# A change to a kernel

A Trainium2 kernel in raw Bass. Each change is traced through the code before it is run; then its result is given, and at the end why.

## The inputs

From the reference program:

~~~python
D_MODEL = 1024
BATCH = 1
SEQ = 512
DEPTH = 2
HEAD_DIM = 64
ROPE_DIM = HEAD_DIM // 4
ROPE_THETA = 500000.0
Q_BLOCK = 128
LN_EPS = 1e-5
DIFF_HEADS = 4
NSA_HEADS = 8
NSA_KV_HEADS = 2
NSA_CMP_LEN = 32
NSA_CMP_STRIDE = 16
NSA_CMP_HIDDEN = 256
NSA_SEL_LEN = 64
NSA_TOPK = 8
NSA_WINDOW = 512
NSA_Q_BLOCK = 64
NSA_N_BRANCH = 3
NSA_BIG = 1e4
NEG = -1e30
FOX_HEADS = D_MODEL // HEAD_DIM
FOX_WIDTH = FOX_HEADS * HEAD_DIM
D_FF = 4 * D_MODEL
ALPHA = (2 * DEPTH) ** 0.25
BETA = (8 * DEPTH) ** -0.25
N_EVEN = (DEPTH + 1) // 2
N_ODD = DEPTH // 2
DIFF_QK = DIFF_HEADS * 2 * HEAD_DIM
DIFF_V = DIFF_HEADS * 2 * HEAD_DIM
NSA_Q = NSA_HEADS * HEAD_DIM
NSA_KV = NSA_KV_HEADS * HEAD_DIM
EVEN_SPLITS = (DIFF_QK, DIFF_QK, DIFF_V, NSA_Q, NSA_KV, NSA_KV, NSA_KV, NSA_KV, NSA_KV, NSA_KV, NSA_HEADS * NSA_N_BRANCH)
EVEN_COLS = sum(EVEN_SPLITS)
EVEN_MIX = DIFF_V + NSA_Q
ODD_SPLITS = (FOX_WIDTH, FOX_WIDTH, FOX_WIDTH, FOX_HEADS)
ODD_COLS = sum(ODD_SPLITS)
DEPTH_2 = 1
def setup_inputs(seed=0):
    out = dict(first_inputs(seed))
    for name, value in second_inputs(seed + 1).items():
        if name != "x":
            out[name + "_2"] = value
    return out
def setup_inputs(seed=0):
    import zlib
    import numpy as np
    out = dict(_drawn_inputs(seed))
    spreads = {}
    factors = {'diff_subln': 23.651,
     'nsa_pe': 30.325,
     'nsa_cmp_b1': 56.516,
     'ctx_2': 8.0,
     'c_ctx_2': 8.0,
     'b_ada_2': 4.245,
     'ssd_conv_b_2': 8.0,
     'ssd_dt_bias_2': 3.251,
     'ssd_d_2': 35.161,
     'ssd_norm_w_2': 4.602,
     'pool_scale_2': 8.0,
     'ln1_b_2': 2.776,
     'ffn_conv_b_2': 8.0,
     'ln2_b_2': 2.852,
     'nsa_cmp_w1': 2.95}
    for name, (base, spread) in spreads.items():
        noise = np.random.default_rng([zlib.crc32(name.encode()), seed]).standard_normal(out[name].shape)
        drawn = base * np.exp(spread * noise) if base else spread * noise
        out[name] = __import__('jax').numpy.asarray(drawn.astype(out[name].dtype))
    for name, factor in factors.items():
        out[name] = (out[name] * factor).astype(out[name].dtype)
    return out
~~~

## The kernel

This version passes the check below. Parts that the changes do not touch are left out, as marked.

~~~python
import math
from contextlib import ExitStack
import numpy as np
import concourse.bass as bass
from concourse import mybir
F32 = mybir.dt.float32
F32R = mybir.dt.float32r
ALU = mybir.AluOpType
ACT = mybir.ActivationFunctionType
AX = mybir.AxisListType
P = 128
D = 1024
S = 512
TT = S // P
KT = D // P
# ... lines 16 to 18 left out
ALPHA = 4.0 ** 0.25
LN_EPS = 1e-5
BIG = 2.0 ** 100
N_CMP = 31
# ... lines 23 to 25 left out
ALPHA_2 = 2.0 ** 0.25
EPS_2 = 1e-6
# ... lines 28 to 30 left out
def shape_constants():
    half = 8
# ... lines 33 to 65 left out
    at, where = 0, {}
# ... lines 67 to 72 left out
    scale = 1.0 / math.sqrt(S * HD)
# ... lines 74 to 79 left out
        heads[h, h * P:(h + 1) * P] = 1
# ... lines 81 to 92 stand in the diff
    where = A["where"]
    st = Stages()
    st.add("x0", tr=8)
    st.add("proj0", quarters=24, act=24)
    st.add("cmp", quarters=8, act=4)
# ... lines 98 to 126 stand in the diff
    SMALL_INPUTS = 5 * 16
# ... lines 128 to 140 left out
    with ctx:
        def sb(name, shape):
            return ctx.enter_context(nc.sbuf_tensor(name + "_sb", shape, F32))
        def pb(name):
            return ctx.enter_context(nc.psum_tensor(name, [P, 512], F32))
        def sem(name):
            return ctx.enter_context(nc.semaphore(name))
        X = sb("X", [P, TT, D])
        with ExitStack() as overlay:
            Hh, Hl, Wh, Wl, XTh, XTl = (overlay.enter_context(nc.sbuf_tensor(name, shape, F32R)) for name, shape in (
# ... lines 151 to 153 left out
        SC = sb("SC", [P, 2, TT, S])
        PT = sb("PT", [P, TT, S])
        qb = sb("qb", [P, 2, S])
        kb = sb("kb", [P, 2, S])
        XT = sb("XT", [P, KT, S])
        ring = sb("ring", [P, 2, 4096])
        raw = ring[:, 1, :].rearrange("p (s q n) -> p s q n", s=2, q=2)
        QT, KTT = wide[:, 0:8, :], wide[:, 8:16, :]
        V = wide[:, 16:24, :].rearrange("p (t h) n -> p t (h n)", t=TT)
        O = wide[:, 24:32, :].rearrange("p (t h) n -> p t (h n)", t=TT)
        table = sb("table", [P, A["table"].shape[1]])
        cols = sb("cols", [P, A["cols"].shape[1]])
# ... lines 166 to 172 stand in the diff
        og = sb("og", [P, TT, P])
        lamrow = og[:, 0:2, :].rearrange("p a (b n) -> p a b n", b=2)
        KS4 = sb("KS4", [P, 4, S])
        KSW = KS4[0:HD, :, :].rearrange("p (a b) n -> p a b n", a=2)
        lam = sb("lam", [P, 8])
        subln = sb("subln", [P, P])
# ... lines 179 to 199 left out
        PC = SC[:, 0, 0:2, :].rearrange("p a b -> p (a b)")[:, 0:8 * TT * N_CMP].rearrange("p (h t n) -> p h t n", h=8, t=TT)
# ... lines 201 to 203 left out
        G = [pb(f"G{i}") for i in range(4)]
        TR = [pb(f"TR{i}") for i in range(2)]
        OB = [pb(f"OB{i}") for i in range(2)]
# ... lines 207 to 212 left out
        BANKS = [G, [TR[0], TR[1], OB[1], OB[0]]]
# ... lines 214 to 217 left out
        quarters = sem("slab_quarters_used")
        act_out = sem("psum_emptied_by_scalar")
        dve_out = sem("psum_emptied_by_vector")
# ... lines 221 to 224 left out
        rope_dve = sem("rope_vector_steps")
# ... lines 226 to 231 stand in the diff
        xt_hi = sem("xt_high_parts")
        hid_hi = sem("hidden_high_parts")
        hid_steps = sem("hidden_float32")
        hidden = sem("hidden_low_parts")
# ... lines 236 to 283 left out
        def high_split(act, stage, n, i=0, first=False):
# ... lines 285 to 289 left out
        def low_split(eng, tt_, stage, n, i=0):
# ... lines 291 to 293 left out
        def n_quarters(stage):
            return sum(a + b for a, b in PARTS[stage])
# ... lines 296 to 305 left out
        ctok = tiles(20, 24).rearrange("p (t n) -> p t n", t=2)
        XW = wide[:, 20:24, :]
        Hn = O
# ... lines 309 to 311 left out
        gbc = KS4[:, :, :].rearrange("p a b -> p (a b)")
# ... lines 313 to 318 left out
        DT, DA = CR[:, 0:768], CR[:, 768:1536]
        PTF = PT[0:16, :, :].rearrange("p a b -> p (a b)")
        CF, RV = PTF[:, 0:768], PTF[:, 768:1536]
# ... lines 322 to 433 left out
        def tensor_second(pe, stage_start, slab_wait, mlp_products, out_products):
            mm_, tr_ = nc.tensor.matmul, nc.tensor.transpose
            def by_feature(stage, src, n_tiles, ready):
                base = st(stage, "tr")
                ready()
                for b in range(KT):
                    if base + b >= 2:
                        pe.wait_ge(tr_out, base + b - 1)
                    for t in range(n_tiles):
                        m = tr_(TR[b % 2][:, t * P:(t + 1) * P], src[:, t, b * P:(b + 1) * P], ident)
                    m.then_inc(tr_ready, 1)
            for q in range(4):
                pe.wait_ge(s_two, V2.of(f"dgb{4 * q + 3}"))
                pe.wait_ge(ln_dve, st("ln_ctx", "ln"))
# ... lines 448 to 455 stand in the diff
            slab_wait(s0)
            for k in range(KT):
                m = mm_(G[2][0:16, 0:CTX], lhsT=slab(s0)[:, k, 0:16], rhs=CT[:, k, :], start=(k == 0), stop=(k == KT - 1))
            P2.do("dtc", m)
            for k in range(KT):
                m = mm_(G[0][0:16, :], lhsT=slab(s0)[:, k, 0:16], rhs=XT[:, k, :], start=(k == 0), stop=(k == KT - 1))
            m.then_inc(quarters, 4)
            for n in range(16):
                if n % 4 == 0:
                    slab_wait(s0 + 1 + n // 4)
# ... lines 466 to 557 left out
            for h in range(8):
# ... lines 559 to 565 left out
                for t in range(TT):
                    T_ = slice(t * P, (t + 1) * P)
# ... lines 568 to 573 left out
            for b in range(4):
# ... lines 575 to 577 left out
                    m = tr_(TR[b % 2][:, t * P:(t + 1) * P], Y[:, t, b * P:(b + 1) * P], ident)
# ... lines 579 to 590 stand in the diff
                for b in range(KT):
                    act.wait_ge(tr_ready, base + b + 1)
                    ac(dst[:, b, :], TR[b % 2][:, 0:n_tiles * P], ACT.Identity, scale=modc[:, scale0 + b:scale0 + b + 1],
                       bias=modc[:, shift0 + b:shift0 + b + 1]).then_inc(tr_out, 1)
# ... lines 595 to 603 stand in the diff
            A2.do("dtc", ac(DT[:, S:S + CTX], G[2][0:16, 0:CTX], ACT.Identity, bias=col("dt_bias", 0, 16)))
            act.wait_ge(quarters, q0 + 4)
            A2.do("dtl", ac(DT[:, 0:S], G[0][0:16, :], ACT.Identity, bias=col("dt_bias", 0, 16)))
# ... lines 607 to 612 left out
            for m in range(9):
                if m < 8:
                    act.wait_ge(quarters, q0 + 4 + m + 1)
# ... lines 616 to 669 left out
            for h in range(8):
# ... lines 671 to 676 left out
                for j in range(TT):
                    if j:
                        m = ac(M[:, j, 0:j * P], G[2 * (h % 2) + 1][:, 0:j * P], ACT.Exp, bias=ncs[:, j, 8 + h:9 + h])
                    if j < 3:
                        m = ac(M[:, j, (j + 1) * P:S], G[2 * (h % 2)][:, (j + 1) * P:S], ACT.Exp, bias=ncs[:, j, h:h + 1])
# ... lines 682 to 685 left out
            A2.do("ss", ac(ys[:, 2, :, :], ys[:, 0, :, :], ACT.Sqrt))
# ... lines 687 to 694 stand in the diff
                if b >= 2:
                    act.wait_ge(tr_out, base + b - 1)
                for dst, sem_ in ((act_buf[b % 2], x_val), (XTh[:, b, :], xt_hi)):
                    ac(dst, TR[b % 2][:, :], ACT.Identity, scale=modc[:, 32 + b:33 + b], bias=modc[:, 24 + b:25 + b]).then_inc(sem_, 1)
            first_splits("ffn2")
            n, u, q, a0, h = 0, 0, st("ffn2", "quarters"), st("ffn2", "act"), st("ffn2", "hidden")
            Q = SPLIT0["ffn2"]
# ... lines 702 to 724 left out
            def high_hidden(i, e):
                act.wait_ge(hid_steps, i * 2 + (h + u // 2 + e + 1))
                ac(hidden_tile(Hh, i, e), SUMS[2 * (e % 2)].unsqueeze(1), ACT.Copy).then_inc(hid_hi, 1)
            act.wait_ge(s_twog, G2.of("padz"))
            for up, down in PARTS["ffn2"]:
# ... lines 730 to 735 left out
                for j in range(down):
# ... lines 737 to 744 stand in the diff
            dve.wait_ge(ada_moved, 16)
            for n, c in enumerate((8, 32, 56)):
# ... lines 747 to 753 left out
            V2.do("bdz", nc.vector.memset(bd[:, :, :], 0.0))
# ... lines 755 to 762 stand in the diff
                    if k == m:
# ... lines 764 to 897 left out
            def gated_residual(x, ps, g, at, alpha=ALPHA_2):
                dve.wait_ge(dve_out, at + (st("out2", "dve") - 1))
                tt(out=ogf, in0=ps, in1=g, op=ALU.mult).then_inc(res_steps, 1)
# ... lines 901 to 912 stand in the diff
                dve.wait_ge(xt_hi, 16 + b + 1)
                tt(out=XTl[:, b, :], in0=act_buf[b % 2], in1=XTh[:, b, :], op=ALU.subtract).then_inc(tr_out, 1)
            a0, q0, h0, u = st("ffn2", "act"), st("ffn2", "quarters"), st("ffn2", "hidden"), 0
# ... lines 916 to 933 left out
            def low_hidden(i, e):
                dve.wait_ge(hid_hi, i * 2 + (h0 + u // 2 + e + 1))
                tt(out=hidden_tile(Hl, i, e), in0=SUMS[2 * (e % 2)].unsqueeze(1), in1=hidden_tile(Hh, i, e), op=ALU.subtract).then_inc(hidden, 1)
            def four_tiles(i, first=False):
                for pair in range(2):
# ... lines 939 to 941 left out
                    taps(i, pair, range(2, 5))
# ... lines 943 to 948 stand in the diff
                with dve.Fori(1, up // 4) as i:
                    four_tiles(i)
# ... lines 951 to 962 stand in the diff
            sp.dma_start(table[:, :], A["table"]).then_inc(s_const, 16)
# ... lines 964 to 966 left out
            def slabs(first, last, q0):
                with sp.Fori(0, (last - first) // 2) as i:
                    for e in range(2):
                        s = first + e
                        sp.wait_ge(quarters, i * 8 + (q0 + 4 * e - 4))
# ... lines 972 to 1039 left out
            sp.wait_ge(ln_dve, st.total["ln"])
            sp.dma_start(out.rearrange("o (t p) d -> p (o t) d", p=P), X[:, :, :]).then_inc(s_out, 16)
            sp.wait_ge(s_out, 16)
        @block.gpsimd
        def _(gp):
# ... lines 1045 to 1047 left out
                         .rearrange("p o (a b d) -> p (o a) b d", a=2, b=2)).then_inc(s_small_in, 16)
            gp.dma_start(subln[:, :], A["diff_subln"].partition_broadcast(P).rearrange("p o d -> p (o d)")).then_inc(s_small_in, 16)
# ... lines 1050 to 1056 stand in the diff
            gp.wait_ge(s_const, CONSTS)
            for r, (g, *_) in enumerate(ROPED0):
# ... lines 1059 to 1065 left out
            for j in range(2):
                for g in range(2):
                    src = KTT[g * HD:(g + 1) * HD, 4 + j, :]
# ... lines 1069 to 1103 left out
        PTS = [XT[:, 0:4, :], XT[:, 4:8, :]]
        TRS = [TR[0], TR[1], G[2], G[3]]
# ... lines 1106 to 1245 left out
        def _(pe):
# ... lines 1247 to 1255 left out
            def transposes(stage, src, ready):
                base = st(stage, "tr")
                for t in range(TT):
                    ready(t)
                    for h in range(2):
                        n = base + 2 * t + h
                        if n >= 2:
                            pe.wait_ge(tr_out, n - 1)
                        for b in range(4):
                            c = (4 * h + b) * P
                            mm = nc.tensor.transpose(TR[h][:, b * P:(b + 1) * P], src[:, t, c:c + P], ident)
                        mm.then_inc(tr_ready, 1)
# ... lines 1268 to 1287 left out
            def mlp_products(stage, tr_stage, ada=None):
                stage_start(stage)
                pe.wait_ge(tr_out, st(tr_stage, "tr") + 8)
                Q, a, v, h = SPLIT0[stage], st(stage, "act"), st(stage, "dve"), st(stage, "hidden")
                per = 2 if stage == "ffn2" else 1
                for part, (up, down) in enumerate(PARTS[stage]):
                    if part:
                        pe.wait_ge(dve_out, v + 4)
                    with pe.Fori(0, up // 4) as i:
                        for m in range(4):
                            pe.wait_ge(w_lo, i * 4 + (Q + m + 1))
# ... lines 1299 to 1302 left out
                        if ada is not None:
                            ada_sums(ada + part, i)
                    Q, a = Q + up, a + up
                    if ada is not None:
# ... lines 1307 to 1313 stand in the diff
                            pe.wait_ge(act_out, a)
                        w = [x[:, (Q + j) % 4, :].rearrange("p (k c) -> p k c", k=2) for x in (Wh, Wl)]
                        for k in range(2):
                            n = 2 * (j // 2) + k
                            pe.wait_ge(hidden, h + n + 1)
                            for t in range(TT):
                                T_ = slice(t * P, (t + 1) * P)
                                for x, (lh, wx) in enumerate(((Hh, w[0]), (Hh, w[1]), (Hl, w[0]))):
# ... lines 1322 to 1327 stand in the diff
            pe.wait_ge(tr_out, 8)
            roped = {g: r for r, (g, *_) in enumerate(ROPED0)}
# ... lines 1330 to 1337 left out
            for g in range(24):
# ... lines 1339 to 1342 left out
                kind, cols_, _ = GROUPS0[g]
                for k in range(KT):
                    w = slab(g // 4)[:, k, cols_[0]:cols_[1]]
                    if kind == "F":
                        mm = nc.tensor.matmul(G[g % 4][:, :], lhsT=w, rhs=XT[:, k, :], start=(k == 0), stop=(k == KT - 1))
# ... lines 1348 to 1388 left out
            for h in range(8):
# ... lines 1390 to 1392 left out
                for t in range(TT):
                    mm = nc.tensor.transpose(TR[h % 2][0:N_CMP, t * P:(t + 1) * P], PC[:, h, t, 0:N_CMP], ident)
# ... lines 1395 to 1398 left out
                for t in range(TT):
                    mm = nc.tensor.matmul(OB[h % 2][:, t * HD:(t + 1) * HD], lhsT=PT[0:N_CMP, h % 2, t * P:(t + 1) * P],
                                          rhs=vcc[:, h // 4, :], start=True, stop=True)
                mm.then_inc(s_smallp, 1)
# ... lines 1403 to 1406 left out
            pe_attend(pe, "nsa", 2, 8, HD, lambda i, j: qb[:, j % 2, :], lambda i, j: KSW[:, j % 2, j // 4, :],
# ... lines 1408 to 1416 stand in the diff
            for g in range(25):
                if g % 4 == 0:
                    slab_wait(s0 + g // 4)
# ... lines 1420 to 1422 left out
                for k in range(KT):
                    if g < 16:
                        mm = nc.tensor.matmul(G[g % 4][:, :], lhsT=sl[:, k, (g % 4) * P:(g % 4 + 1) * P], rhs=XT[:, k, :],
                                              start=(k == 0), stop=(k == KT - 1))
                    elif g < 24:
                        t = g % 4
                        mm = nc.tensor.matmul(G[t][:, :], lhsT=XT[:, k, t * P:(t + 1) * P], rhs=sl[:, k, :],
                                              start=(k == 0), stop=(k == KT - 1))
                    else:
                        mm = nc.tensor.matmul(G[0][0:16, :], lhsT=sl[:, k, 0:16], rhs=XT[:, k, :],
                                              start=(k == 0), stop=(k == KT - 1))
                mm.then_inc(quarters, 4 if g == 24 else 1)
            pe.wait_ge(act_out, a0 + 25)
            pe.wait_ge(tr_out, st("x2", "tr") + 8)
            pe.wait_ge(crow_in, 80)
            pe_attend(pe, "fox", 8, 2, HD + 2, lambda i, j: qb[:, j % 2, :], lambda i, j: kb[:, j % 2, :],
# ... lines 1439 to 1445 stand in the diff
        def _(act):
            def copies(stage):
                base = st(stage, "tr")
                for n in range(8):
                    act.wait_ge(tr_ready, base + n + 1)
# ... lines 1451 to 1459 stand in the diff
            def split_copies(stage):
                base = st(stage, "tr")
                for n in range(8):
                    act.wait_ge(tr_ready, base + n + 1)
# ... lines 1464 to 1514 left out
            nc.scalar.activation(PC[:, :, :, :], PC[:, :, :, :], ACT.Exp, scale=-1.0).then_inc(s_smalla, 1)
# ... lines 1516 to 1523 left out
            act.wait_ge(s_small, SMALL["rms"])
# ... lines 1525 to 1535 stand in the diff
                act.wait_ge(quarters, q0 + (g + 1 if g < 24 else 28))
                if g < 8:
                    o, i_, sc_ = KTT[:, g, :], G[g % 4][:, :], 1.0
                elif g < 16:
# ... lines 1540 to 1542 left out
                else:
                    o, i_ = crow[:, 0, :], G[0][0:16, :]
                    nc.scalar.activation(o, i_, ACT.Identity, bias=cols[0:16, 4:5]).then_inc(act_out, 1)
                    continue
                nc.scalar.activation(o, i_, ACT.Copy, scale=sc_).then_inc(act_out, 1)
            act.wait_ge(s_small, SMALL["fabs"])
            nc.scalar.activation(crow[:, 2, :], crow[:, 1, :], ACT.Exp, scale=-1.0).then_inc(s_smalla, 1)
            act.wait_ge(s_smalla, SMALLA["fexp"])
# ... lines 1551 to 1562 stand in the diff
            def step(ins, wait=True):
                small[0] += 1
                ins.then_inc(s_small, 1)
                if wait:
# ... lines 1567 to 1579 stand in the diff
                        dve.wait_ge(ada_in[(k // 2) % 2], j * 32 + 16 * (8 * part + k // 4 + 1))
# ... lines 1581 to 1585 left out
                    else:
                        dve.wait_ge(ada_steps, j * 8 + (32 * part + k))
                        nc.vector.scalar_tensor_tensor(out=ogf, in0=w, scalar=c, in1=ogf, op0=ALU.mult, op1=ALU.add).then_inc(ada_steps, 1)
            def ada_move(part, j, less=0):
                dve.wait_ge(ada_cols, j + (4 * part + 1 - less))
                at = 48 + 4 * part if isinstance(j, int) and j - less == 3 else j * 4 + (12 * part - 4 * less)
                dst, bias = ((x[:, bass.ds(at + o, 4)] if not isinstance(at, int) else x[:, at + o:at + o + 4]) for x, o in ((modc, 0), (cols2, 16)))
                nc.vector.tensor_tensor(out=dst, in0=OB[0][:, 0:4], in1=bias, op=ALU.add).then_inc(ada_moved, 1)
            def xt_low(stage, done):
                for n in range(8):
                    dve.wait_ge(xt_hi, done + n + 1)
                    t, h = n // 2, n % 2
# ... lines 1598 to 1603 stand in the diff
                def four(part, i):
                    if not (isinstance(i, int) and i == 0):
                        ada_move(part, i, 1)
                    for m in range(4):
# ... lines 1608 to 1612 left out
                        at = bass.ds(i * 4 + m, 1) if not isinstance(i, int) else slice(4 * i + m, 4 * i + m + 1)
# ... lines 1614 to 1618 left out
                for part, (up, down) in enumerate(PARTS[stage]):
                    four(ada + part, 0)
                    with dve.Fori(1, 3) as i:
                        four(ada + part, i)
                    four(ada + part, 3)
                    n, u = n + up, u + up
                    ada_move(ada + part, 3)
                    for j in range(down):
# ... lines 1627 to 1671 stand in the diff
            step(nc.vector.tensor_reduce(lam[:, 0:2], lamrow[:, :, 0, :], AX.X, ALU.add))
            mark("lam")
            step(nc.vector.tensor_scalar(subln[:, :], subln[:, :], 1.0 - LAM_INIT, None, ALU.mult))
            for r, (g, *dst) in enumerate(ROPED0):
                which, idx = dst
# ... lines 1677 to 1790 left out
            mark("mixed0")
# ... lines 1792 to 1794 left out
            step(nc.vector.tensor_scalar(cc, cc, 1.0, None, ALU.add))
# ... lines 1796 to 1806 stand in the diff
            mark("fabs")
# ... lines 1808 to 1810 left out
            step(nc.vector.tensor_tensor(out=crow[:, 0, :], in0=crow[:, 0, :], in1=crow[:, 1, :], op=ALU.subtract))
            step(nc.vector.tensor_tensor_scan(out=crow[:, 1, :], data0=crow[:, 0, :], data1=crow[:, 0, :], initial=0.0,
                                              op0=ALU.add, op1=ALU.bypass))
# ... lines 1814 to 1825 stand in the diff
    out = []
# ... lines 1827 to 1842 left out
def kernel(**inputs):
# ... lines 1844 to 1850 left out
        up, down = up_chunks(a["mlp_w_up"][i]), down_chunks(a["mlp_w_down"][i], ((0, 16), (16, 32)))
# ... lines 1852 to 1867 left out
    down = down_chunks(a["ffn_w_down_2"][0], ((0, 12), (12, 22)))
# ... lines 1869 to 1897 left out
    A = {n: nc.dram_tensor(n, v.shape, F32, kind="ExternalInput").ap() for n, v in arrays.items()}
    A["where"] = where
    A["crow"] = nc.dram_tensor("forget_rows", (16, 2, S), F32, kind="Internal").ap()
# ... lines 1901 to 1904 left out
~~~

## The check

Each version is built for the chip and then run in the instruction-level simulator with its race detector on. The run must end, and the outputs must be finite and agree with the reference within bounds. A version can fail by a data race, a semaphore race, a deadlock, NaN or inf, wrong values, a read of memory that it has not written, or a refusal by the build. The simulator fills memory that was never written with NaN and refuses most reads of bytes that still belong to an earlier tile.

## Change 1, to the kernel above

~~~diff
--- before.py
+++ after.py
@@ -81,12 +81,15 @@
     return table, where, dft_len, dft_ch, heads
 class Stages:
     def __init__(self):
-        self.total, self.base, self.before = {}, {}, {}
+        self.total, self.base, self.before, self.own = {}, {}, {}, {}
     def add(self, stage, **counts):
         self.before[stage] = dict(self.total)
         for what, n in counts.items():
             self.base[stage, what] = self.total.get(what, 0)
+            self.own[stage, what] = n
             self.total[what] = self.total.get(what, 0) + n
+    def total_until(self, stage, what, rest):
+        return self.base[stage, what] + self.own[stage, what] - rest
     def __call__(self, stage, what):
         return self.base[stage, what]
 def build(nc, A, out, debug=None):
@@ -98,29 +101,44 @@
     st.add("diff", units=8, loads=2)
     st.add("nsa", units=16, loads=1)
     st.add("mixed0", tr=8)
-    st.add("out0", quarters=8, dve=8, ln=26, std=1)
+    st.add("out0", quarters=8, dve=8, ln=32, std=4)
     st.add("x1", tr=8)
-    st.add("mlp0", quarters=64, act=32, hidden=32, dve=16, ln=26, std=1)
+    st.add("mlp0", quarters=64, act=32, hidden=32, dve=16, ln=32, std=4)
     st.add("x2", tr=8)
     st.add("proj1", quarters=28, act=25)
     st.add("fox", units=16)
     st.add("mixed1", tr=8)
-    st.add("out1", quarters=8, dve=8, ln=26, std=1)
+    st.add("out1", quarters=8, dve=8, ln=32, std=4)
     st.add("x3", tr=8)
-    st.add("mlp1", quarters=64, act=32, hidden=32, dve=16, ln=26, std=1)
-    st.add("ln_ctx", ln=10, std=1)
+    st.add("mlp1", quarters=64, act=32, hidden=32, dve=16, ln=32, std=4)
+    st.add("ln_ctx", ln=12, std=2)
     st.add("x_ctx", tr=8)
-    st.add("ln_x", ln=18, std=1)
+    st.add("ln_x", ln=24, std=4)
     st.add("x4", tr=8)
     st.add("w_in", quarters=20)
     st.add("dft", quarters=4)
-    st.add("out2", quarters=8, dve=8, ln=26, std=1)
-    st.add("ln_ffn", ln=18, std=1)
+    st.add("out2", quarters=8, dve=8, ln=56, std=8)
     st.add("x5", tr=8)
-    st.add("ffn2", quarters=66, act=44, hidden=22, dve=16, ln=26, std=1)
+    st.add("ffn2", quarters=66, act=44, hidden=22, dve=16, ln=32, std=4)
     SLAB = {}
     for stage, n in (("proj0", 6), ("cmp", 2), ("out0", 2), ("proj1", 7), ("out1", 2), ("w_in", 5), ("dft", 1), ("out2", 2)):
         SLAB[stage] = sum(n_ for _, n_ in SLAB.values()), n
+    PLAIN = ("s0", "s1", "ag", "ve", "rc", "nm")
+    FULL = PLAIN + ("ga", "bi")
+    LN_ORDER = {}
+    for stage in ("out0", "out1"):
+        LN_ORDER[stage] = [(op, t) for t in range(TT) for op in FULL]
+    LN_ORDER["out2"] = [(op, t) for t in range(TT) for op in FULL + tuple(op + "'" for op in PLAIN)]
+    for stage in ("mlp0", "mlp1", "ffn2"):
+        LN_ORDER[stage] = [(op, t) for t in range(TT + 1) for op, t in
+                           ([("nm", t - 1)] if t else []) + ([(op, t) for op in PLAIN[:5]] if t < TT else [])
+                           + ([("ga", t - 1), ("bi", t - 1)] if t else [])]
+    for stage, n in (("ln_ctx", 2), ("ln_x", TT)):
+        LN_ORDER[stage] = [(op, t) for t in range(n) for op in PLAIN[:2]] + [(op, t) for op in PLAIN[2:] for t in range(n)]
+    LN_PLACE = {(stage, *x): st(stage, "ln") + i + 1 for stage, order in LN_ORDER.items() for i, x in enumerate(order)}
+    for stage, order in LN_ORDER.items():
+        assert len(order) == {"out2": 56, "ln_ctx": 12, "ln_x": 24}.get(stage, 32)
+    NORMS = ("out0", "mlp0", "out1", "mlp1", "out2", "ffn2")
     PARTS = {"mlp0": ((16, 16), (16, 16)), "mlp1": ((16, 16), (16, 16)), "ffn2": ((24, 12), (20, 10))}
     SPLIT0 = {"mlp0": 0, "mlp1": 64, "ffn2": 128}
     CONSTS = 2 * 16
@@ -166,7 +184,7 @@
         rows = sb("rows", [P, 2, D])
         stat = sb("stat", [P, TT, 2, 6])
         agg = sb("agg", [P, TT, 2])
-        rstd = sb("rstd", [P, 3, TT])
+        rstd = sb("rstd", [P, 4, TT])
         mn = sb("mn", [P, 2, TT])
         sm = sb("sm", [P, 2, TT])
         rs = sb("rs", [P, 2, TT])
@@ -226,6 +244,8 @@
         gb_in = sem("gain_bias_in")
         ln_dve = sem("layer_norm_vector_steps")
         ln_std = sem("layer_norm_deviations")
+        ln_norm = sem("layer_norm_normalized")
+        down_done = sem("down_tiles_in_psum")
         raw_in = [sem("raw_even_in"), sem("raw_odd_in")]
         w_hi = sem("weight_high_parts")
         w_lo = sem("weight_low_parts")
@@ -448,8 +468,8 @@
                 for n in range(4):
                     m = mm_(G[q][:, n * P:(n + 1) * P], lhsT=ones[:, :], rhs=DGB(4 * q + n), start=True, stop=True)
                 P2.do(f"gb{q}", m)
-            by_feature("x_ctx", ctok, 2, lambda: pe.wait_ge(ln_dve, st("ln_ctx", "ln") + 10))
-            by_feature("x4", Hn, TT, lambda: pe.wait_ge(ln_dve, st("ln_x", "ln") + 18))
+            by_feature("x_ctx", ctok, 2, lambda: pe.wait_ge(ln_norm, st("ln_ctx", "std") + 2))
+            by_feature("x4", Hn, TT, lambda: pe.wait_ge(ln_norm, st("ln_x", "std") + 4))
             s0 = SLAB["w_in"][0]
             pe.wait_ge(tr_out, st("x4", "tr") + 8)
             pe.wait_ge(s_twoa, A2.of("gb3"))
@@ -579,12 +599,12 @@
                 P2.do(f"ym{b}", m)
             pe.wait_ge(s_twoa, A2.of("ym3"))
             out_products("out2", "x4")
-            by_feature("x5", Hn, TT, lambda: pe.wait_ge(ln_dve, st("ln_ffn", "ln") + 18))
+            by_feature("x5", Hn, TT, lambda: pe.wait_ge(ln_norm, st("out2", "std") + 8))
             mlp_products("ffn2", "x5")
         def hidden_tile(x, i, e):
             at = 2 * i + e if isinstance(i, int) else i * 2 + e if e >= 0 else (i - 1) * 2 + (e + 2)
             return x[:, at:at + 1, :] if isinstance(at, int) else x[:, bass.ds(at, 1), :]
-        def scalar_second(act, first_splits, deviation):
+        def scalar_second(act, first_splits, normalize):
             ac = nc.scalar.activation
             def modulated(stage, dst, n_tiles, scale0, shift0):
                 base = st(stage, "tr")
@@ -595,9 +615,9 @@
             for q in range(4):
                 act.wait_ge(s_twop, P2.of(f"gb{q}"))
                 A2.do(f"gb{q}", ac(gbc[:, q * 512:(q + 1) * 512], G[q][:, :], ACT.Copy))
-            deviation("ln_ctx", 8)
+            normalize("ln_ctx", ctok, ctok)
             modulated("x_ctx", CT, 2, 56, 48)
-            deviation("ln_x")
+            normalize("ln_x", X, Hn)
             modulated("x4", XT, TT, 8, 0)
             q0 = st("w_in", "quarters")
             act.wait_ge(s_twop, P2.of("dtc"))
@@ -687,8 +707,7 @@
             for b in range(4):
                 act.wait_ge(s_twop, P2.of(f"ym{b}"))
                 A2.do(f"ym{b}", ac(XT[:, b, :], TR[b % 2][:, :], ACT.Copy, scale=col("norm", b)))
-            deviation("out2")
-            deviation("ln_ffn")
+            normalize("out2", then=Hn)
             base, v = st("x5", "tr"), 0
             for b in range(KT):
                 act.wait_ge(tr_ready, base + b + 1)
@@ -737,8 +756,8 @@
                     if n + j + 3 < n_quarters("ffn2"):
                         high_split(act, "ffn2", n + j + 3)
                 n += down
-            deviation("ffn2")
-        def vector_second(dve, residual, layer_norm):
+            normalize("ffn2")
+        def vector_second(dve, down_wait, layer_norm):
             tt, ts, stt = nc.vector.tensor_tensor, nc.vector.tensor_scalar, nc.vector.scalar_tensor_tensor
             def own(name):
                 dve.wait_ge(s_two, V2.of(name))
@@ -755,8 +774,8 @@
             V2.do("pwz", nc.vector.memset(poolw[:, :, :], 0.0))
             dve.wait_ge(s_ctx, 16)
             own("mod3")
-            layer_norm("ln_ctx", EPS_2, n_tiles=2, src=ctok, dst=ctok)
-            layer_norm("ln_x", EPS_2, src=X, dst=Hn)
+            layer_norm("ln_ctx", EPS_2, src=ctok)
+            layer_norm("ln_x", EPS_2)
             own("halfw")
             for m in range(9):
                 for k, w in CONV:
@@ -901,12 +920,13 @@
                 dve.wait_ge(res_steps, at)
                 stt(out=x, in0=x, scalar=alpha, in1=ogf, op0=ALU.mult, op1=ALU.add).then_inc(dve_out, 1)
             q0 = st("out2", "quarters")
-            for n in range(8):
-                h, t = n // 4, n % 4
+            def mixed(h, t):
+                n = 4 * h + t
                 dve.wait_ge(quarters, q0 + n + 1)
                 gated_residual(X[:, t, h * 512:(h + 1) * 512], G[t][:, :], gbc[:, h * 512:(h + 1) * 512], n + 1)
-            layer_norm("out2", EPS_2)
-            layer_norm("ln_ffn", EPS_2, src=X, dst=Hn, again=True)
+            for t in range(TT):
+                mixed(0, t)
+            layer_norm("out2", EPS_2, residual_of=lambda t: mixed(1, t), eps_then=EPS_2)
             base = st("x5", "tr")
             for b in range(KT):
                 dve.wait_ge(x_val, b + 1)
@@ -943,6 +963,9 @@
                     if not (first and pair == 0):
                         low_hidden(i, pair - 1)
                     taps(i, pair, range(5, 8))
+            def fed(half, t, alpha, at):
+                c = slice(half * 512, (half + 1) * 512)
+                gated_residual(X[:, t, c], BANKS[half][t][:, :], gbc[:, 1024 + half * 512:1536 + half * 512], at, alpha)
             q = q0
             for part, (up, down) in enumerate(PARTS["ffn2"]):
                 four_tiles(0, True)
@@ -951,12 +974,16 @@
                 product(up // 4, -1)
                 low_hidden(up // 4, -1)
                 q, u = q + up + down, u + up
+                if part == 0:
+                    for half in range(2):
+                        dve.wait_ge(quarters, q - 1 + half)
+                        for t in range(TT):
+                            fed(half, t, ALPHA_2, 8 + 4 * half + t + 1)
+            def last_tile(t):
+                down_wait("ffn2", t)
                 for half in range(2):
-                    dve.wait_ge(quarters, q - 1 + half)
-                    for t in range(TT):
-                        gated_residual(X[:, t, half * 512:(half + 1) * 512], BANKS[half][t][:, :], gbc[:, 1024 + half * 512:1536 + half * 512],
-                                       8 + 8 * part + 4 * half + t + 1, 1.0 if part else ALPHA_2)
-            layer_norm("ffn2", EPS_2)
+                    fed(half, t, 1.0, 16 + 2 * t + half + 1)
+            layer_norm("ffn2", EPS_2, residual_of=last_tile)
         @block.sync
         def _(sp):
             sp.dma_start(X[:, :, :], A["x"].rearrange("o (t p) d -> p (o t) d", p=P)).then_inc(s_x, 16)
@@ -1050,7 +1077,7 @@
             gp.dma_start(cols2[:, :], A["cols2"]).then_inc(s_small_in, 16)
             def gain_bias(n, gain, bias):
                 if n:
-                    gp.wait_ge(ln_dve, 26 * n if n < 5 else st("ln_ffn", "ln"))
+                    gp.wait_ge(ln_dve, LN_PLACE[NORMS[n - 1], "bi", TT - 1])
                 gp.dma_start(rows[:, 0, :], gain.partition_broadcast(P)).then_inc(gb_in, 16)
                 gp.dma_start(rows[:, 1, :], bias.partition_broadcast(P)).then_inc(gb_in, 16)
             gain_bias(0, A["ln_gain"][0, 0, :], A["ln_bias"][0, 0, :])
@@ -1307,7 +1334,7 @@
                         pe.wait_ge(ada_moved, 4 * (ada + part) + 4)
                     if part:
                         pe.wait_ge(dve_out, v + 8)
-                    for j in range(down):
+                    for j in range(down - 2 * part):
                         half = 1 - j % 2 if j < down - 2 else j % 2
                         pe.wait_ge(w_lo, Q + j + 1)
                         if j == 1:
@@ -1322,6 +1349,19 @@
                                     mm = nc.tensor.matmul(BANKS[half][t][:, :], lhsT=lh[:, n, T_], rhs=wx[:, k, :],
                                                           start=(n == 0 and x == 0), stop=(n == down - 1 and x == 2))
                         mm.then_inc(quarters, 1)
+                    if part:
+                        pe.wait_ge(w_lo, Q + down)
+                        pe.wait_ge(hidden, h + down)
+                        for t in range(TT):
+                            T_ = slice(t * P, (t + 1) * P)
+                            for half in range(2):
+                                w = [x[:, (Q + down - 2 + half) % 4, :].rearrange("p (k c) -> p k c", k=2) for x in (Wh, Wl)]
+                                for k in range(2):
+                                    n = down - 2 + k
+                                    for x, (lh, wx) in enumerate(((Hh, w[0]), (Hh, w[1]), (Hl, w[0]))):
+                                        mm = nc.tensor.matmul(BANKS[half][t][:, :], lhsT=lh[:, n, T_], rhs=wx[:, k, :],
+                                                              start=False, stop=(k == 1 and x == 2))
+                            mm.then_inc(down_done if t < TT - 1 else quarters, 1 if t < TT - 1 else 2)
                     Q, h = Q + down, h + up // per
             pe.wait_ge(s_const, CONSTS)
             transposes("x0", X, lambda t: pe.wait_ge(s_x, 16))
@@ -1408,9 +1448,9 @@
                       lambda i, j, b: V[:, b, 512 + (j % 2) * P + (j // 4) * HD:512 + (j % 2) * P + (j // 4) * HD + HD], HD, 1)
             transposes("mixed0", O, lambda t: pe.wait_ge(s_small, SMALL["rms"] + 2 * (t + 1)))
             out_products("out0", "mixed0")
-            transposes("x1", X, lambda t: pe.wait_ge(ln_dve, 14 + 3 * (t + 1)))
+            transposes("x1", X, lambda t: pe.wait_ge(ln_dve, LN_PLACE["out0", "bi", t]))
             mlp_products("mlp0", "x1", ada=0)
-            transposes("x2", X, lambda t: pe.wait_ge(ln_dve, 26 + 14 + 3 * (t + 1)))
+            transposes("x2", X, lambda t: pe.wait_ge(ln_dve, LN_PLACE["mlp0", "bi", t]))
             stage_start("proj1")
             pe.wait_ge(tr_out, st("x2", "tr") + 8)
             s0, a0 = SLAB["proj1"][0], st("proj1", "act")
@@ -1439,7 +1479,7 @@
                       lambda i, j, b: V[:, b, bass.ds(i * P + j * HD, HD)] if not isinstance(i, int) else V[:, b, i * P + j * HD:i * P + (j + 1) * HD], HD, 4)
             transposes("mixed1", O, lambda t: pe.wait_ge(o_used, st("fox", "units") + 16))
             out_products("out1", "mixed1")
-            transposes("x3", X, lambda t: pe.wait_ge(ln_dve, 52 + 14 + 3 * (t + 1)))
+            transposes("x3", X, lambda t: pe.wait_ge(ln_dve, LN_PLACE["out1", "bi", t]))
             mlp_products("mlp1", "x3", ada=2)
             tensor_second(pe, stage_start, slab_wait, mlp_products, out_products)
         @block.scalar
@@ -1451,9 +1491,27 @@
                     t, h = n // 2, n % 2
                     nc.scalar.activation(XT[:, 4 * h:4 * h + 4, t * P:(t + 1) * P], TR[h][:, :].rearrange("p (b c) -> p b c", b=4),
                                          ACT.Copy).then_inc(tr_out, 1)
-            def deviation(stage, steps=14):
-                act.wait_ge(ln_dve, st(stage, "ln") + steps)
-                nc.scalar.activation(rstd[:, 2, :], rstd[:, 1, :], ACT.Sqrt).then_inc(ln_std, 1)
+            def normalize(stage, src=X, dst=X, then=None):
+                n = max(t for _, t in LN_ORDER[stage]) + 1
+                def root(t, mark=""):
+                    act.wait_ge(ln_dve, LN_PLACE[stage, "rc" + mark, t])
+                    nc.scalar.activation(rstd[:, 2, t:t + 1], rstd[:, 1, t:t + 1], ACT.Sqrt).then_inc(ln_std, 1)
+                def apply(t, dst, mark=""):
+                    act.wait_ge(ln_dve, LN_PLACE[stage, "nm" + mark, t])
+                    nc.scalar.activation(dst[:, t, :], src[:, t, :], ACT.Identity, scale=rstd[:, 2, t:t + 1],
+                                         bias=rstd[:, 3, t:t + 1]).then_inc(ln_norm, 1)
+                if stage in ("ln_ctx", "ln_x"):
+                    for t in range(n):
+                        root(t)
+                    for t in range(n):
+                        apply(t, dst)
+                else:
+                    for t in range(n):
+                        root(t)
+                        apply(t, dst)
+                        if then is not None:
+                            root(t, "'")
+                            apply(t, then, "'")
             def first_splits(stage):
                 for n in range(3):
                     high_split(act, stage, n, first=True)
@@ -1525,11 +1583,11 @@
             nc.scalar.activation(rmsq[:, 1, :], rmsq[:, 0, :], ACT.Sqrt).then_inc(s_smalla, 1)
             nc.scalar.activation(csil[:, 0, :, :].rearrange("p a k -> p (a k)"), cols2[:, 0:16], ACT.Exp, scale=-1.0).then_inc(s_smalla, 1)
             copies("mixed0")
-            deviation("out0")
+            normalize("out0")
             split_copies("x1")
             first_splits("mlp0")
             relu("mlp0")
-            deviation("mlp0")
+            normalize("mlp0")
             copies("x2")
             a0, q0 = st("proj1", "act"), st("proj1", "quarters")
             for g in range(25):
@@ -1551,12 +1609,12 @@
             nc.scalar.activation(crow[:, 1, :], crow[:, 2, :], ACT.Ln, bias=1.0).then_inc(s_smalla, 1)
             act_attend(act, "fox", 8, 2)
             copies("mixed1")
-            deviation("out1")
+            normalize("out1")
             split_copies("x3")
             first_splits("mlp1")
             relu("mlp1")
-            deviation("mlp1")
-            scalar_second(act, first_splits, deviation)
+            normalize("mlp1")
+            scalar_second(act, first_splits, normalize)
         @block.vector
         def _(dve):
             small = [0]
@@ -1567,13 +1625,14 @@
                     dve.wait_ge(s_small, small[0])
             def mark(name, add=0):
                 assert SMALL[name] == small[0] + add, (name, SMALL[name], small[0] + add)
-            def residual(stage, alpha):
-                q0 = st(stage, "quarters")
-                for h in range(2):
-                    for t in range(TT):
-                        dve.wait_ge(quarters, q0 + 4 * h + t + 1)
-                        nc.vector.scalar_tensor_tensor(out=X[:, t, h * 512:(h + 1) * 512], in0=X[:, t, h * 512:(h + 1) * 512], scalar=alpha,
-                                                       in1=G[t][:, :], op0=ALU.mult, op1=ALU.add).then_inc(dve_out, 1)
+            def residual(stage, alpha, h, t):
+                dve.wait_ge(quarters, st(stage, "quarters") + 4 * h + t + 1)
+                nc.vector.scalar_tensor_tensor(out=X[:, t, h * 512:(h + 1) * 512], in0=X[:, t, h * 512:(h + 1) * 512], scalar=alpha,
+                                               in1=G[t][:, :], op0=ALU.mult, op1=ALU.add).then_inc(dve_out, 1)
+            def out_norm(stage):
+                for t in range(TT):
+                    residual(stage, ALPHA, 0, t)
+                layer_norm(stage, LN_EPS, residual_of=lambda t: residual(stage, ALPHA, 1, t))
             def ada_steps_of(part, j, ks):
                 for k in ks:
                     if k % 2 == 0:
@@ -1598,6 +1657,11 @@
                     x = [y[:, 4 * h:4 * h + 4, t * P:(t + 1) * P] for y in (XTl, XTh)]
                     nc.vector.tensor_tensor(out=x[0], in0=TR[h][:, :].rearrange("p (b c) -> p b c", b=4), in1=x[1],
                                             op=ALU.subtract).then_inc(tr_out, 1)
+            def down_wait(stage, t):
+                if t < TT - 1:
+                    dve.wait_ge(down_done, 3 * ("mlp0", "mlp1", "ffn2").index(stage) + t + 1)
+                else:
+                    dve.wait_ge(quarters, st(stage, "quarters") + n_quarters(stage))
             def mlp(stage, alpha, ada):
                 n, u = 0, 0
                 q, h = st(stage, "quarters"), st(stage, "hidden")
@@ -1627,45 +1691,63 @@
                         if n + j + 3 < n_quarters(stage):
                             low_split(dve, nc.vector.tensor_tensor, stage, n + j + 3)
                     n += down
+                    def add(half, t, scale):
+                        nc.vector.scalar_tensor_tensor(out=X[:, t, half * 512:(half + 1) * 512], in0=X[:, t, half * 512:(half + 1) * 512],
+                                                       scalar=scale, in1=BANKS[half][t][:, :],
+                                                       op0=ALU.mult, op1=ALU.add).then_inc(dve_out, 1)
+                    if part == 0:
+                        for half in range(2):
+                            dve.wait_ge(quarters, q + n - 1 + half)
+                            for t in range(TT):
+                                add(half, t, alpha)
+                def last_tile(t):
+                    down_wait(stage, t)
+                    dve.wait_ge(dve_out, st(stage, "dve") + 8)
                     for half in range(2):
-                        dve.wait_ge(quarters, q + n - 1 + half)
-                        for t in range(TT):
-                            if part:
-                                dve.wait_ge(dve_out, st(stage, "dve") + 4 * half + t + 1)
-                            nc.vector.scalar_tensor_tensor(out=X[:, t, half * 512:(half + 1) * 512], in0=X[:, t, half * 512:(half + 1) * 512],
-                                                           scalar=1.0 if part else alpha, in1=BANKS[half][t][:, :],
-                                                           op0=ALU.mult, op1=ALU.add).then_inc(dve_out, 1)
+                        add(half, t, 1.0)
+                layer_norm(stage, LN_EPS, residual_of=last_tile)
             norms = [0]
-            def layer_norm(stage, eps, n_tiles=TT, src=X, dst=None, again=False):
-                b = st(stage, "ln")
-                for t in range(n_tiles):
-                    if (stage, "dve") in st.base:
-                        dve.wait_ge(dve_out, st(stage, "dve") + (4 if stage[:3] == "out" else 12) + t + 1)
-                    elif again and t == 0:
-                        dve.wait_ge(ln_dve, b)
-                    for h in range(2):
-                        nc.vector.bn_stats(stat[:, t, h, :], src[:, t, h * 512:(h + 1) * 512]).then_inc(ln_dve, 1)
-                for t in range(n_tiles):
-                    dve.wait_ge(ln_dve, b + 2 * t + 2)
-                    nc.vector.bn_aggr(agg[:, t, :], stat[:, t, :, :]).then_inc(ln_dve, 1)
-                b += 3 * n_tiles
-                dve.wait_ge(ln_dve, b)
-                nc.vector.tensor_scalar(rstd[:, 0, :], agg[:, :, 1], eps, None, ALU.add).then_inc(ln_dve, 1)
-                dve.wait_ge(ln_dve, b + 1)
-                nc.vector.reciprocal(rstd[:, 1, :], rstd[:, 0, :]).then_inc(ln_dve, 1)
-                b += 2
-                dve.wait_ge(ln_std, st(stage, "std") + 1)
-                if dst is None:
-                    norms[0] += 1
-                    dve.wait_ge(gb_in, 32 * norms[0])
-                for t in range(n_tiles):
-                    nc.vector.tensor_scalar((src if dst is None else dst)[:, t, :], src[:, t, :], agg[:, t, 0:1], rstd[:, 2, t:t + 1],
-                                            ALU.subtract, ALU.mult).then_inc(ln_dve, 1)
-                    if dst is None:
-                        dve.wait_ge(ln_dve, b + 3 * t + 1)
-                        nc.vector.tensor_tensor(out=X[:, t, :], in0=X[:, t, :], in1=rows[:, 0, :], op=ALU.mult).then_inc(ln_dve, 1)
-                        dve.wait_ge(ln_dve, b + 3 * t + 2)
-                        nc.vector.tensor_tensor(out=X[:, t, :], in0=X[:, t, :], in1=rows[:, 1, :], op=ALU.add).then_inc(ln_dve, 1)
+            def layer_norm(stage, eps, src=X, residual_of=None, eps_then=None):
+                def own(op, t):
+                    dve.wait_ge(ln_dve, LN_PLACE[stage, op, t])
+                applied, roots = st(stage, "std"), 0
+                double = stage == "out2"
+                for op, t in LN_ORDER[stage]:
+                    mark = op[2:]
+                    r = rstd[:, :, t:t + 1]
+                    nth = 1 + (2 * t + (mark == "'") if double else t)
+                    op = op[:2]
+                    if op in ("s0", "s1"):
+                        h = int(op[1])
+                        if h == 0 and not mark and residual_of is not None:
+                            residual_of(t)
+                            dve.wait_ge(dve_out, st.total_until(stage, "dve", (TT - 1 - t) * (1 if stage[:3] == "out" else 2)))
+                        if h == 0 and mark:
+                            own("bi", t)
+                        ins = nc.vector.bn_stats(stat[:, t, h, :], src[:, t, h * 512:(h + 1) * 512])
+                    elif op == "ag":
+                        own("s1" + mark, t)
+                        ins = nc.vector.bn_aggr(agg[:, t, :], stat[:, t, :, :])
+                    elif op == "ve":
+                        own("ag" + mark, t)
+                        ins = nc.vector.tensor_scalar(r[:, 0, :], agg[:, t, 1:2], eps if not mark else eps_then, None, ALU.add)
+                    elif op == "rc":
+                        own("ve" + mark, t)
+                        ins = nc.vector.reciprocal(r[:, 1, :], r[:, 0, :])
+                    elif op == "nm":
+                        dve.wait_ge(ln_std, applied + nth)
+                        ins = nc.vector.scalar_tensor_tensor(out=r[:, 3, :], in0=agg[:, t, 0:1], scalar=-1.0, in1=r[:, 2, :],
+                                                             op0=ALU.mult, op1=ALU.mult)
+                    elif op == "ga":
+                        if t == 0:
+                            norms[0] += 1
+                            dve.wait_ge(gb_in, 32 * norms[0])
+                        dve.wait_ge(ln_norm, applied + nth)
+                        ins = nc.vector.tensor_tensor(out=X[:, t, :], in0=X[:, t, :], in1=rows[:, 0, :], op=ALU.mult)
+                    else:
+                        own("ga", t)
+                        ins = nc.vector.tensor_tensor(out=X[:, t, :], in0=X[:, t, :], in1=rows[:, 1, :], op=ALU.add)
+                    ins.then_inc(ln_dve, 1)
             dve.wait_ge(s_const, CONSTS)
             dve.wait_ge(s_small_in, SMALL_INPUTS)
             step(nc.vector.tensor_tensor(out=lamrow[:, :, 0, :], in0=lamrow[:, :, 0, :], in1=lamrow[:, :, 1, :], op=ALU.mult))
@@ -1796,11 +1878,9 @@
             step(nc.vector.reciprocal(cc, cc))
             step(nc.vector.tensor_tensor(out=cs_, in0=cc, in1=cols2[:, 0:16], op=ALU.mult))
             step(nc.vector.memset(ones[:, :], 1.0))
-            residual("out0", ALPHA)
-            layer_norm("out0", LN_EPS)
+            out_norm("out0")
             xt_low("x1", 0)
             mlp("mlp0", ALPHA, ada=0)
-            layer_norm("mlp0", LN_EPS)
             dve.wait_ge(act_out, st("proj1", "act") + 25)
             step(nc.vector.tensor_scalar(crow[:, 2, :], crow[:, 0, :], -1.0, None, ALU.mult))
             step(nc.vector.tensor_tensor(out=crow[:, 1, :], in0=crow[:, 0, :], in1=crow[:, 2, :], op=ALU.max))
@@ -1814,12 +1894,10 @@
             step(nc.vector.tensor_scalar(crow[:, 2, :], crow[:, 1, :], -1.0, None, ALU.mult))
             mark("fox")
             dve_attend(dve, "fox", 8, 2, HD, fin_fox)
-            residual("out1", ALPHA)
-            layer_norm("out1", LN_EPS)
+            out_norm("out1")
             xt_low("x3", 8)
             mlp("mlp1", ALPHA, ada=2)
-            layer_norm("mlp1", LN_EPS)
-            vector_second(dve, residual, layer_norm)
+            vector_second(dve, down_wait, layer_norm)
 def slab_layout(w, width=512):
     K, n = w.shape
     w = np.pad(w, ((0, 0), (0, -n % width)))
~~~

### Trace

1. The hunks in order:
   - `Stages` gains `own` and `total_until`.
   - The `ln`/`std` counts change. `ln_ffn` merges into `out2`. `LN_ORDER`, `LN_PLACE` and `NORMS` appear.
   - `rstd` goes from 3 to 4 rows. Semaphores `ln_norm` and `down_done` are new.
   - PE waits for `x_ctx`, `x4` and `x5` move to `ln_norm`.
   - `deviation` becomes ACT `normalize`, touching `rstd`, `X`, `ctok` and `Hn`.
   - In `vector_second`, `out2` is interleaved by tile and `fed`/`last_tile` replace the ffn2 tail.
   - GpSimd `gain_bias` waits on `LN_PLACE`.
   - The last two down chunks of part 1 are reordered by tile, over `BANKS` and `quarters`.
   - The waits of `x1`, `x2` and `x3` change. DVE `residual`, `mlp` and `layer_norm` are rewritten.

2. Do the counts agree with the orders?
   - out0: 8 ops × 4 = 32. out2: 14 × 4 = 56. ln_ctx: 2·2 + 4·2 = 12. ln_x: 8 + 16 = 24.
   - mlp order: t=0 gives s0,s1,ag,ve,rc of 0. t=1 gives nm0, five ops of 1, ga0, bi0. t=4 gives nm3, ga3, bi3. That is 4+20+8 = 32.
   - The inner `for op, t in` rebinds `t` only after its list is built, so the outer range is undisturbed.
   - One `ln_dve` increment follows each op in that same order, so every `LN_PLACE` is the true count.

3. Std counts: out0, mlp0, out1, mlp1, ln_x and ffn2 have 4, ln_ctx 2, out2 8. ACT increments `ln_std` per root and `ln_norm` per apply, equally often. In out2, tile 2 first norm: `nth = 1 + 4` = 5; ACT has by then done root0, root0', root1, root1', root2, which is 5. The prime gives 6. Correct.

4. Is a cycle possible between DVE and ACT?
   - In out0, DVE reaches `rc` of 0; ACT root0 waits for it; `nm` waits `ln_std`; apply0 waits `nm`; `ga` waits `ln_norm`. It advances.
   - In mlp, DVE after nm0 runs tile 1 through rc1, then ga0. ACT apply0 needs nm0 and root1 needs rc1; both come earlier in the DVE order than what DVE waits for.
   - For ln_ctx and ln_x, ACT does all roots and then all applies. DVE issues all `rc` before any `nm`, which fits.
   - ACT's `modulated("x_ctx")` needs only PE after `ln_norm`, and no DVE step of ln_x. No cycle.

5. Operands and formula. `r[:, 3, :]` = (mean · -1) · r2, with [P,1] shapes throughout in SBUF. ACT computes r2·x + r3, which is (x − mean)·r2, with r2 = sqrt(1/(var+eps)). The Trainium skill's ScalarE page gives `func(scale * in + bias)` with per-partition pointers. Row 3 is written by `nm`, and apply waits for exactly that place. Row 2 was written by ACT itself, but `nm` waited on that root's `ln_std`, so apply is ordered behind its completion too. The same-engine read is therefore covered by a semaphore chain.

6. Reuse of stat, agg and rstd in out2's second norm.
   - s0' waits `own("bi", t)`, past ag, nm and the `ln_norm` wait of ga. So stat, agg and rstd columns of t have no open reader.
   - root' overwrites row 2 after rc', hence after apply. nm' overwrites row 3 after apply finished.
   - Between ln_ctx and ln_x: `ag` of ln_x waits a count above all of ln_ctx. `nm` of ln_x waits for a root issued after `modulated("x_ctx")`, which needed both ln_ctx applies. Closed.

7. Residual counts.
   - out0, t=0: `total_until` = base+8−3 = base+5, after four h=0 adds and residual(1,0). t=3: base+8. The `dve_out` order, h=0 tiles then h=1 tiles, is the old one, so PE's waits for `G` keep their meaning.
   - mlp: t=0 gives base+16−6 = base+10, part 0's eight plus two. t=3 gives base+16.
   - `last_tile` waits base+8 before adding to `X`, closing the write-after-write with part 0.

8. `gated_residual` in ffn2. It waits `at + out2base − 1`. Part 0's first: at=9, so 8 after out2. Part 1, t=0, half=0: at=17, so 16 earlier steps. t=3, half=1: at=24, waiting 23. `res_steps` waits the same index. `ogf` is never overwritten before its reader finishes.

9. The PE tail with down=16, Q at the start of the down part.
   - The loop now stops at j=13. Old j=14 had half 0, j=15 half 1, both with n=14,15. New slot `(Q+14+half)%4` and n=`down-2+k` match.
   - Waits `Q+16` and `h+16` cover both. For ffn2 down=10: slots Q+8 and Q+9, n=8,9, `hidden` h+10 = 20//2. `start=False` is right, since j=0,1 opened each bank.
   - `stop` falls on the last product. `act_out` at j==1 is still inside the loop.

10. Does a split wait on the withheld increments? Splits inside the down loop run only while `n + j + 3 < n_quarters`, so the last is at j=12. Its slot is freed by a chunk four earlier, outside the final two. `quarters` then rises by 2, reaching 64 or 66 as counted in `st.add`. No consumer is starved.

11. PSUM during the tail. Could DVE read a bank while PE writes it? Tile t uses `G[t]` and one of TR0, TR1, OB1, OB0; PE moves to different banks for t+1. `down_done` sits on the last matmul of tile t, half 1. The Trainium skill's TensorE page says matmuls complete in program order, so half 0 is done as well. Values: mlp0 1–3, mlp1 4–6, ffn2 7–9, tile 3 by `quarters`. Ordered.

12. `x2` transposes write TR0 and TR1 already at t=0, after `bi` of tile 0. TR1 holds tile 1's half-1 sum. In the mlp order, tile 1's residual and its `dve_out` wait precede ga0 and bi0, so TR1 has been read by then. `G` and OB are reused only after all eight `tr_out`, hence after bi3. For `x1` and `x3`, DVE reads only `G`, so TR is free. The staggered order closes what looked like the tightest bank conflict.

13. The early `Hn` write in out2: tile 0 of `O` is written by ACT while PE still computes tiles 1–3. `O` lies in `wide`. Do those products read `wide`? `out_products`' body is left out; its stage operand is written as `XT[:, b, :]` just before, in a separate buffer, with weights in `ring`. Earlier `Y` transposes precede it through `ym3`. No printed reader of `O` remains. The x5 reader waits `std + 8`.

14. `X` against ACT: apply(t) writes `X[:, t, :]` after nm(t), which follows the statistics; ga waits `ln_norm`. Apply' reads `X` after bi; the next writer is ffn2 part 0, behind x5 transposes that waited for all eight applies. `ctok` in place is ordered behind `nm`, itself after the `s_ctx` wait.

15. `rows`: `gain_bias(n)` waits bi of tile 3 of the preceding norm; all ga/bi of that stage come before it, and out2's primes do not read `rows`. `norms[0]` rises once per stage, at ga of tile 0. The final store waits `st.total["ln"]`, which is bi3 of ffn2. `rstd` grows 16 bytes per partition.

16. Weighing: no fault found. The riskiest new access is PE's TR1 write for `x2` at tile 0; `LN_PLACE["mlp0", "bi", t]` with the staggered mlp order closes it. The remaining risk lies in left-out lines that might still use the old counts. A pass is forecast.

Verdict before the run: it passes the check (chance of passing: 88 in 100).

### Result

The version passed the check.

## Why change 1 passed

A near version deadlocked:

~~~text
DeadlockException: Deadlock detected!
simulate(): machine quiescent with 23 timeline(s) still parked — deadlock:
  core 0 I-11080: parked on SemWait { wait: SyncWait { sync_type: semaphore, id: 107, ant_name: Some("psum_emptied_by_vector"), wait_mode: sem_ge_imm, wait_value: Some(21), wait_reg: None }, receive_overhead_ns: 7 }
  core 0 I-222: parked on SemWait { wait: SyncWait { sync_type: semaphore, id: 105, ant_name: Some("slab_quarters_used"), wait_mode: sem_ge_reg, wait_value: None, wait_reg: Some("SP_tmp_219") }, receive_overhead_ns: 0 }
[cut]
~~~

From that version to this one:

~~~diff
--- before.py
+++ after.py
@@ -1722,5 +1722,5 @@
                         if h == 0 and not mark and residual_of is not None:
                             residual_of(t)
-                            dve.wait_ge(dve_out, st.total_until(stage, "dve", TT - 1 - t))
+                            dve.wait_ge(dve_out, st.total_until(stage, "dve", (TT - 1 - t) * (1 if stage[:3] == "out" else 2)))
                         if h == 0 and mark:
                             own("bi", t)
~~~

The easiest place to break was the wait before a tile's statistics. In `mlp0`, `last_tile` adds two halves per tile after part 0's eight adds. When tile 0's statistics start, at most 8 + 2 = 10 of the stage's 16 `dve_out` steps have been issued. `out0` takes 8 before it, so the count can reach 18.

The near version waited for `total_until(stage, "dve", TT - 1 - t)`, which is 8 + 16 − 3 = 21. The parked wait on `psum_emptied_by_vector` has `wait_value: Some(21)`. The missing increments come from tiles 1 and 2, issued later by the same Vector queue, so the wait can never be met. The parked sync wait on `slab_quarters_used` is likely downstream of it.

The passing line multiplies the rest by `(1 if stage[:3] == "out" else 2)`: 8 + 16 − 6 = 18 at tile 0, and 24 at tile 3. In an `out` stage the four half-0 adds come first and each tile adds one more, so factor 1 is right there: base + 5 to base + 8.

The rule comes from the code and the message: a queue must not wait for increments that only its own later instructions make. The near version on a chip is not run; by the same count it would hang.

The trace in hindsight. The forecast was right. Step 7 decided it: it counts base+10 for tile 0 of an MLP stage, exactly the number the near version had as base+13. One claim is false as worded. Step 10 says "the last is at j=12"; that holds for the MLP stages (48 + 12 + 3 = 63 < 64), but in ffn2 the count before the down part is 24 + 12 + 20 = 56, so the last split is at j=6 (65 < 66). The finding stands. Steps 9, 10 and 13 lean partly on left-out lines: the split helpers and chunk layout, and `out_products` and `Y`. The pass settles those doubts for the simulator only.

To carry over. When a residual loop is interleaved with per-tile norms, recount each tile's wait from the increments already issued on that queue, separately for stages that add one half per tile and stages that add two.
